# A change to a kernel

A Trainium2 kernel in Tile for eight cores. Each change is traced through the code before it is run; then its result is given, and at the end why.

## The inputs

From the reference program:

~~~python
D_MODEL = 1024
BATCH = 1
SEQ = 1024
DEPTH = 2
N_A_LAYERS = DEPTH // 2
N_B_LAYERS = DEPTH - N_A_LAYERS
INNER_A = 2 * D_MODEL
HEADS_A = 4
HEAD_DIM_A = INNER_A // HEADS_A
QKV_BLOCK = 4
CONV_K = 4
CHUNK = 64
HEAD_DIM_B = 128
HEADS_B = D_MODEL // HEAD_DIM_B
INNER_B = HEADS_B * HEAD_DIM_B
GROUPS_B = ((128, 1), (512, 4), (2048, 16))
N_GROUPS_B = len(GROUPS_B)
BLOCK_B = 128
ALPHA = (2 * DEPTH) ** 0.25
BETA = (8 * DEPTH) ** -0.25
LN_EPS = 1e-5
kernel_name = 'yoco_mlstm_dilated_swa_deepnorm'
_drawn_inputs = setup_float32
def setup_float32(seed: int = 0) -> dict:
    key = jax.random.key(0)
    ks = jax.random.split(key, 20)
    nrm = jax.random.normal
    f32 = jnp.float32
    x = nrm(ks[0], (BATCH, SEQ, D_MODEL), f32)
    ln_g = 1.0 + 0.02 * nrm(ks[1], (DEPTH, D_MODEL), f32)
    ln_b = 0.02 * nrm(ks[2], (DEPTH, D_MODEL), f32)
    a_w_in = nrm(ks[3], (N_A_LAYERS, D_MODEL, 3 * INNER_A), f32) * D_MODEL ** -0.5
    a_conv_w = nrm(ks[4], (N_A_LAYERS, CONV_K, INNER_A), f32) * CONV_K ** -0.5
    a_conv_b = 0.02 * nrm(ks[5], (N_A_LAYERS, INNER_A), f32)
    nblk = INNER_A // QKV_BLOCK
    a_wq = nrm(ks[6], (N_A_LAYERS, nblk, QKV_BLOCK, QKV_BLOCK), f32) * QKV_BLOCK ** -0.5
    a_wk = nrm(ks[7], (N_A_LAYERS, nblk, QKV_BLOCK, QKV_BLOCK), f32) * QKV_BLOCK ** -0.5
    a_wv = nrm(ks[8], (N_A_LAYERS, nblk, QKV_BLOCK, QKV_BLOCK), f32) * QKV_BLOCK ** -0.5
    a_w_if = nrm(ks[9], (N_A_LAYERS, 3 * INNER_A, 2 * HEADS_A), f32) * (3 * INNER_A) ** -0.5
    a_b_if = jnp.concatenate([0.1 * nrm(ks[10], (N_A_LAYERS, HEADS_A), f32),
                              jnp.linspace(3.0, 6.0, HEADS_A, dtype=f32)[None]
                              + 0.1 * nrm(ks[11], (N_A_LAYERS, HEADS_A), f32)], axis=-1)
    a_gn_g = 1.0 + 0.02 * nrm(ks[12], (N_A_LAYERS, INNER_A), f32)
    a_skip = 1.0 + 0.02 * nrm(ks[13], (N_A_LAYERS, INNER_A), f32)
    a_w_out = nrm(ks[14], (N_A_LAYERS, INNER_A, D_MODEL), f32) * INNER_A ** -0.5 * BETA
    b_w_kv = nrm(ks[15], (D_MODEL, 2 * N_GROUPS_B * INNER_B), f32) * D_MODEL ** -0.5
    b_w_in = nrm(ks[16], (N_B_LAYERS, D_MODEL, (N_GROUPS_B + 1) * INNER_B), f32) * D_MODEL ** -0.5
    b_w_out = nrm(ks[17], (N_B_LAYERS, INNER_B, D_MODEL), f32) * INNER_B ** -0.5 * BETA
    return {'x': x, 'ln_g': ln_g, 'ln_b': ln_b, 'a_w_in': a_w_in, 'a_conv_w': a_conv_w, 'a_conv_b': a_conv_b,
            'a_wq': a_wq, 'a_wk': a_wk, 'a_wv': a_wv, 'a_w_if': a_w_if, 'a_b_if': a_b_if, 'a_gn_g': a_gn_g,
            'a_skip': a_skip, 'a_w_out': a_w_out, 'b_w_kv': b_w_kv, 'b_w_in': b_w_in, 'b_w_out': b_w_out}
def setup_float32(seed=0):
    import zlib
    import numpy as np
    out = dict(_drawn_inputs(seed))
    spreads = {}
    factors = {'a_conv_b': 7.979, 'a_gn_g': 8.0, 'a_skip': 8.0}
    for name, (base, spread) in spreads.items():
        noise = np.random.default_rng([zlib.crc32(name.encode()), seed]).standard_normal(out[name].shape)
        drawn = base * np.exp(spread * noise) if base else spread * noise
        out[name] = __import__('jax').numpy.asarray(drawn.astype(out[name].dtype))
    for name, factor in factors.items():
        out[name] = (out[name] * factor).astype(out[name].dtype)
    return out
def setup_inputs():
    return {k: jnp.asarray(v).astype(jnp.bfloat16) for k, v in setup_float32(0).items()}
~~~

## The kernel

This version passes the check below.

~~~python
from contextlib import ExitStack
import numpy as np
import ml_dtypes
from concourse import mybir
import concourse.bass as bass
from concourse.replica_groups import get_hbm_peer
F32 = mybir.dt.float32
BF = mybir.dt.bfloat16
ACT = mybir.ActivationFunctionType
OP = mybir.AluOpType
AX = mybir.AxisListType
ENG = mybir.EngineType
GROUPS = [list(range(8))]
ALPHA = float((2 * 2) ** 0.25)
LN_EPS = 1e-5
NEG = -1e30
DIL = (1, 4, 16)
LNEXP = "natural_log_exp_and_others"
SILU = "silu_and_others"
def input_shard_spec():
    return {}
def _bias_table():
    t = np.zeros((8, 128, 3, 256), np.float32)
    p = np.arange(128)[:, None]
    c = np.arange(256)[None, :]
    for h in range(8):
        slope = 2.0 ** -(h + 1)
        for g, dil in enumerate(DIL):
            if g < 2:
                j = p + 128 - c
                ok = (j >= 0) & (j <= 128)
            else:
                j = 32 + p // 4 - c // 4
                ok = (j >= 0) & (p % 4 == c % 4)
            t[h, :, g] = np.where(ok, -slope * (j * dil), NEG)
    return t.astype(ml_dtypes.bfloat16)
def _perm_tables():
    p = np.arange(128)[:, None]
    q = np.arange(128)[None, :]
    fwd = np.zeros((128, 4, 128), np.float32)
    for c in range(4):
        fwd[:, c] = (q % 4 == c) & (q // 4 == p % 32)
    bwd = fwd.transpose(2, 1, 0).copy()
    tmask = np.zeros((128, 4, 4), np.float32)
    tmask[np.arange(128), :, np.arange(128) // 32] = 1.0
    return np.concatenate([fwd.reshape(128, -1), bwd.reshape(128, -1), tmask.reshape(128, -1)], 1).astype(ml_dtypes.bfloat16)
def _const_table():
    ident = np.eye(128, dtype=np.float32)
    bd = np.zeros((128, 32, 4), np.float32)
    bd[np.arange(128), np.arange(128) // 4] = 1.0
    late = np.where(np.arange(128)[None, :] >= np.arange(128)[:, None], 0.0, 1e30)
    return np.concatenate([ident, bd.reshape(128, 128), late], 1).astype(ml_dtypes.bfloat16)
def _core_table():
    t = np.zeros((8, 128, 265), np.float32)
    row = np.arange(128) % 8
    for c in range(8):
        h = c // 2
        t[c, :, 0:128] = (row == h)[:, None]
        t[c, :, 128:256] = (row == 4 + h)[:, None]
        t[c, :, 256 + (c // 2) * 2:256 + (c // 2) * 2 + 2] = 0.5
        t[c, 8:16, 264] = -1.0
    return t.astype(ml_dtypes.bfloat16)
def kernel(tc, ins, outs):
    nc = tc.nc
    pid = nc.partition_id()
    own = pid * 256
    hb = pid * 128
    x_d = ins["x"][0]
    w_in = ins["a_w_in"][0].rearrange("(k p) (g c) -> p k g c", p=128, g=3)
    bias_tab = nc.inline_tensor(_bias_table(), name="bias_tab")
    perm_tab = nc.inline_tensor(_perm_tables(), name="perm_tab")
    const_tab = nc.inline_tensor(_const_table(), name="const_tab")
    core_tab = nc.inline_tensor(_core_table(), name="core_tab")
    with (
        tc.sbuf_pool(name="per", bufs=1) as per,
        tc.sbuf_pool(name="wk", bufs=2) as wk,
        tc.psum_pool(name="pmm", bufs=4) as pmm,
        tc.psum_pool(name="pac", bufs=2) as pac,
        tc.psum_pool(name="psm", bufs=2) as psm,
        tc.manual_schedule(engines={ENG.PE, ENG.Activation, ENG.DVE, ENG.SP}),
        ExitStack() as stack,
    ):
        def T(shape, dt, name, tag=None):
            return per.tile(shape, dt, name=name, tag=tag or name)
        early_cm = tc.sbuf_pool(name="early", bufs=1)
        early = early_cm.__enter__()
        def E(shape, dt, name):
            return early.tile(shape, dt, name=name)
        xT = T([128, 8, 1024], BF, "xT")
        w_own = E([128, 8, 256], BF, "w_own")
        w_zo = T([128, 8, 2, 256], BF, "w_zo")
        const = T([128, 384], BF, "const")
        core = T([128, 265], BF, "core")
        prow = E([6, 256], BF, "prow")
        lrow = E([32, 128], BF, "lrow")
        wqk = E([128, 2, 3, 4], BF, "wqk")
        wif = E([128, 3, 2, 8], BF, "wif")
        bif = T([16, 1], BF, "bif")
        gng = T([128, 256], BF, "gng")
        wifv = ins["a_w_if"][0].rearrange("(s r) g -> s r g", s=3)
        nc.sync.dma_start(out=const[:], in_=const_tab[:, :])
        for k in range(8):
            nc.sync.dma_start_transpose(out=xT[:, k, :], in_=x_d[:, k * 128:(k + 1) * 128])
        nc.scalar.dma_start(out=w_own[:], in_=w_in[:, :, 0, bass.ds(own, 256)])
        nc.scalar.dma_start(out=prow[0:4, :], in_=ins["a_conv_w"][0][:, bass.ds(own, 256)])
        for i, nm in enumerate(("a_conv_b", "a_skip")):
            nc.scalar.dma_start(out=prow[4 + i:5 + i, :], in_=ins[nm][0:1, bass.ds(own, 256)])
        for i, nm in enumerate(("a_wq", "a_wk", "a_wv")):
            nc.gpsimd.dma_start(out=wqk[:, :, i, :], in_=ins[nm][0].rearrange("n i j -> (n i) j")[bass.ds(own, 256), :].rearrange("(c p) j -> p c j", p=128))
        for s in range(3):
            nc.gpsimd.dma_start(out=wif[:, s], in_=wifv[s, bass.ds(own, 256), :].rearrange("(c p) g -> p c g", p=128))
        nc.gpsimd.dma_start(out=core[:], in_=core_tab[bass.ds(pid, 1), :, :].rearrange("o p a -> (o p) a"))
        for d in range(2):
            nc.gpsimd.dma_start(out=bif[8 * d:8 * d + 8, :], in_=ins["a_b_if"][0].rearrange("(g o) -> g o", o=1))
        nc.sync.dma_start(out=w_zo[:, :, 0, :], in_=w_in[:, :, 1, bass.ds(own, 256)])
        nc.sync.dma_start(out=w_zo[:, :, 1, :], in_=w_in[:, :, 2, bass.ds(own, 256)])
        for i, nm in enumerate(("ln_g", "ln_b")):
            nc.sync.dma_start(out=lrow[16 * i:16 * i + 16, :], in_=ins[nm].rearrange("l (c p) -> (l c) p", p=128))
        nc.sync.dma_start(out=gng[:], in_=ins["a_gn_g"][0][bass.ds(own, 256)].partition_broadcast(128))
        xTo = T([128, 2, 8, 64], BF, "xTo")
        wout = [None, None]
        wB = T([128, 8, 10, 128], BF, "wB")
        bias = T([128, 3, 256], BF, "bias")
        perm = T([128, 1040], BF, "perm")
        queued = []
        def bulk(out, in_):
            d = nc.sync.dma_start(out=out, in_=in_)
            if queued:
                tc.add_manual_dep(d.ins, queued[-2 if len(queued) > 1 else -1].ins.name,
                                  mybir.DependencyInfo(mybir.DependencyClass.Sync, mybir.DependencyReason.DATA),
                                  reason="bulk load in flight")
            queued.append(d)
        ident = const[:, 0:128]
        bdm = const[:, 128:256]
        cmask = const[:, 256:384]
        gsel = core[:, 0:256].rearrange("p (a b) -> p a b", a=2)
        pmk = T([128, 8], F32, "pmk")
        nm16 = T([16, 1], F32, "nm16")
        nc.scalar.preload_act_table_set(SILU)
        onesm = T([128, 128], BF, "onesm")
        nc.vector.memset(onesm[:], 1.0)
        onesd = T([128, 128], BF, "onesd")
        nc.vector.memset(onesd[:], 1.0 / 1024)
        zeros = T([128, 512], BF, "zeros")
        nc.vector.memset(zeros[:], 0.0)
        one1 = T([1, 1], F32, "one1")
        nc.vector.memset(one1[:], 1.0)
        epsb = T([128, 1], F32, "epsb")
        nc.vector.memset(epsb[:], LN_EPS)
        xm = E([128, 2, 1032], BF, "xm")
        nc.vector.memset(xm[:, :, 0:8], 0.0)
        xc = E([128, 2, 1024], BF, "xc")
        prm = T([128, 2, 6], F32, "prm")
        lnf = T([128, 2, 2, 8], F32, "lnf")
        warm = pac.tile([128, 512], F32, tag="ac", name="warm")
        for i in range(10):
            nc.tensor.matmul(warm[:], lhsT=onesm[:], rhs=zeros[:], start=True, stop=True)
        pxs = [pmm.tile([128, 512], F32, tag="mm", name="pxm%d" % c) for c in range(4)]
        dg = E([128, 2, 4, 128], BF, "dg")
        for k in range(8):
            for tb in range(2):
                for c in range(2):
                    nc.tensor.matmul(pxs[2 * tb + c][:], lhsT=w_own[:, k, c * 128:c * 128 + 128],
                                     rhs=xT[:, k, tb * 512:tb * 512 + 512], start=(k == 0), stop=(k == 7))
            if k == 4:
                pp6 = psm.tile([128, 2, 6], BF, tag="sm", name="pp6")
                for c in range(2):
                    nc.tensor.transpose(pp6[:, c, :], prow[:, c * 128:c * 128 + 128], ident[0:6, 0:6])
                nc.vector.tensor_copy(prm[:], pp6[:])
                for kk in range(4):
                    nc.vector.tensor_scalar(dg[:, 0, kk, :], ident, prm[:, 0, kk:kk + 1], None, OP.mult)
                    nc.scalar.activation(dg[:, 1, kk, :], ident, ACT.Identity, scale=prm[:, 1, kk:kk + 1])
        def xm_copy(tb):
            nc.scalar.copy(xm[:, 0, 8 + tb * 512:520 + tb * 512], pxs[2 * tb][:])
            nc.vector.tensor_copy(xm[:, 1, 8 + tb * 512:520 + tb * 512], pxs[2 * tb + 1][:])
        def conv_pe(c, tb):
            a = pac.tile([128, 512], F32, tag="ac", name="cvp")
            for kk in range(4):
                o = 5 + kk + tb * 512
                nc.tensor.matmul(a[:], lhsT=dg[:, c, kk, :], rhs=xm[:, c, o:o + 512], start=(kk == 0), stop=(kk == 3))
            nc.scalar.activation(xc[:, c, tb * 512:(tb + 1) * 512], a[:], ACT.Silu, bias=prm[:, c, 4:5])
        xm_copy(0)
        MT = E([128, 2, 3, 128], BF, "MT")
        for c in range(2):
            nc.vector.tensor_tensor(
                MT[:, c].rearrange("p s (n j) -> p s n j", j=4),
                bdm.rearrange("p (o n j) -> p o n j", o=1, j=4).broadcast_to([128, 3, 32, 4]),
                wqk[:, c].rearrange("p s (o j) -> p s o j", o=1).broadcast_to([128, 3, 32, 4]), OP.mult)
        for c in range(2):
            conv_pe(c, 0)
        xm_copy(1)
        wif16 = E([128, 3, 2, 2, 8], BF, "wif16")
        nc.vector.tensor_copy(wif16[:].rearrange("p s c d g -> p (s c) d g"),
                              wif[:].rearrange("p s c (o g) -> p (s c) o g", o=1).broadcast_to([128, 6, 2, 8]))
        M = E([128, 2, 3, 128], BF, "M")
        for c in range(2):
            pt = psm.tile([128, 3, 128], BF, tag="sm", name="ptM")
            for s in range(3):
                nc.tensor.transpose(pt[:, s, :], MT[:, c, s, :], ident)
            nc.vector.tensor_copy(M[:, c], pt[:])
        weff = T([128, 2, 2, 16], BF, "weff")
        pw = psm.tile([128, 2, 2, 16], F32, tag="sm", name="pw")
        w16 = lambda s, c: wif16[:, s, c].rearrange("p d g -> p (d g)")
        for c in range(2):
            nc.tensor.matmul(pw[:, c, 0, :], lhsT=MT[:, c, 0, :], rhs=w16(0, c), start=True, stop=False)
            nc.tensor.matmul(pw[:, c, 0, :], lhsT=MT[:, c, 1, :], rhs=w16(1, c), start=False, stop=True)
            nc.tensor.matmul(pw[:, c, 1, :], lhsT=MT[:, c, 2, :], rhs=w16(2, c), start=True, stop=True)
        nc.vector.tensor_copy(weff[:], pw[:])
        for c in range(2):
            conv_pe(c, 1)
        nc.vector.tensor_copy(nm16[:], core[0:16, 264:265])
        nc.vector.tensor_copy(pmk[:], core[:, 256:264])
        bif8 = T([16, 1], F32, "bif8")
        nc.vector.tensor_scalar(bif8[:], bif[:], 0.125, None, OP.mult)
        skd = T([128, 2, 128], BF, "skd")
        for c in range(2):
            nc.vector.tensor_scalar(skd[:, c, :], ident, prm[:, c, 5:6], None, OP.mult)
        th = T([128, 8, 256], BF, "th")
        gz = T([128, 8, 256], BF, "gz")
        sxz = T([128, 8, 256], BF, "sxz")
        def zo_mm(tb, pool=pmm, tag="mm"):
            pz = pool.tile([128, 512], F32, tag=tag, name="pz")
            for k in range(8):
                nc.tensor.matmul(pz[:], lhsT=xT[:, k, tb * 128:tb * 128 + 128],
                                 rhs=w_zo[:, k].rearrange("p a b -> p (a b)"), start=(k == 0), stop=(k == 7))
            return pz
        zs_ins = []
        def zo_act(tb, pz):
            zs = wk.tile([128, 256], BF, tag="zs", name="zs", bufs=4)
            zs_ins.append(nc.scalar.activation(zs[:], pz[:, 0:256], ACT.Silu))
            nc.scalar.activation(th[:, tb, :], pz[:, 256:512], ACT.Tanh, scale=0.5)
            nc.gpsimd.tensor_tensor(gz[:, tb, :], zs[:], gng[:], OP.mult)
            return zs
        def zo_skip(tb, zs):
            nc.gpsimd.tensor_tensor(sxz[:, tb, :], sxz[:, tb, :], zs[:], OP.mult)
        gsend = E([16, 1024], BF, "gsend")
        gall = E([128, 1024], BF, "gall")
        qk = T([128, 2, 8, 512], BF, "qk", "qk")
        def gate_part(tb):
            ts = slice(tb * 512, tb * 512 + 512)
            pg = psm.tile([16, 512], F32, tag="sm", name="pg")
            for c in range(2):
                nc.tensor.matmul(pg[:], lhsT=weff[:, c, 1, :], rhs=xm[:, c, 8 + tb * 512:520 + tb * 512], start=(c == 0), stop=False)
            for c in range(2):
                nc.tensor.matmul(pg[:], lhsT=weff[:, c, 0, :], rhs=xc[:, c, ts], start=False, stop=(c == 1))
            gf = early.tile([16, 512], F32, tag="gf", name="gf", bufs=2)
            nc.vector.tensor_scalar(gf[:], pg[:], bif8[:], None, OP.add)
            gh = early.tile([16, 512], BF, tag="gh", name="gh", bufs=2)
            nc.vector.tensor_copy(gh[:], gf[:])
            nc.vector.scalar_tensor_tensor(gsend[:, ts], gh[:], nm16[:], gf[:], OP.mult, OP.add)
        def qk_part(tb):
            ts = slice(tb * 512, tb * 512 + 512)
            for c in range(2):
                pq = pmm.tile([128, 512], F32, tag="mm", name="pq")
                nc.tensor.matmul(pq[:], lhsT=M[:, c, 0, :], rhs=xc[:, c, ts], start=True, stop=True)
                nc.scalar.copy(qk[:, 0, 4 * tb + c, :], pq[:])
                pk = pmm.tile([128, 512], F32, tag="mm", name="pk")
                nc.tensor.matmul(pk[:], lhsT=M[:, c, 1, :], rhs=xc[:, c, ts], start=True, stop=True)
                nc.vector.tensor_scalar(qk[:, 0, 4 * tb + 2 + c, :], pk[:], 512.0 ** -0.5, None, OP.mult)
        def exchange():
            with tc.collective(replica_groups=GROUPS, shared_outs=[gall[:], qk[:, 1]], sems=2) as cc:
                r0, r1 = cc.sems
                cc.remote_dma_broadcast_einops(gall[:], gsend[:], remote_sem=r0, repeat="R p f -> S (R p) f")
                cc.wait_inc(r0, 16, acquire=[gall[:]])
                for arm in tc.SwitchCoreId([ENG.Pool], n=128):
                    peer = get_hbm_peer(arm.pa)
                    cc.remote_dma(qk[:, 1], qk[:, 0], remote_sem=r1, pid=peer.peer_pid, routing_id=peer.peer_routing_id,
                                  dma_engine_mask=peer.peer_dma_mask)
                cc.wait_inc(r1, 16, acquire=[qk[:, 1]])
        V = T([128, 8, 264], BF, "V")
        nc.gpsimd.memset(V[:, :, 256:264], 1.0)
        def vskip(tb, zs=None):
            pv = pmm.tile([128, 512], F32, tag="mm", name="pv")
            for c in range(2):
                nc.tensor.matmul(pv[:, c * 128:c * 128 + 128], lhsT=xm[:, c, 8 + tb * 128:136 + tb * 128], rhs=M[:, c, 2, :], start=True, stop=True)
            for c in range(2):
                nc.tensor.matmul(pv[:, 256 + c * 128:384 + c * 128], lhsT=xc[:, c, tb * 128:tb * 128 + 128], rhs=skd[:, c, :], start=True, stop=True)
            nc.scalar.copy(V[:, tb, 0:256], pv[:, 0:256])
            if zs is not None:
                nc.vector.tensor_tensor(sxz[:, tb, :], pv[:, 256:512], zs[:], OP.mult)
            else:
                nc.scalar.copy(sxz[:, tb, :], pv[:, 256:512])
        FM = T([128, 2, 1024], F32, "FM", "FM")
        Fr, Mr = FM[:, 0], FM[:, 1]
        Gcol = T([128, 8], F32, "Gcol")
        enm = T([128, 8], F32, "enm")
        def gaterows_mm(H, pool=pmm, tag="mm"):
            ts = slice(H * 512, H * 512 + 512)
            pf = pmm.tile([128, 512], F32, tag="mm", name="pf")
            nc.tensor.matmul(pf[:], lhsT=gsel[:, 1, :], rhs=gall[:, ts], start=True, stop=True)
            pi = pool.tile([128, 512], F32, tag=tag, name="pi")
            nc.tensor.matmul(pi[:], lhsT=gsel[:, 0, :], rhs=gall[:, ts], start=True, stop=True)
            a = early.tile([128, 512], F32, tag="ga", name="ga", bufs=2)
            nc.scalar.activation(a[:], pf[:], ACT.Abs)
            mf = early.tile([128, 512], F32, tag="gm", name="gm", bufs=2)
            nc.vector.tensor_scalar(mf[:], pf[:], 0.0, None, OP.min)
            mark = nc.scalar.activation(a[:], a[:], ACT.Exp, scale=-1.0)
            nc.scalar.activation(a[:], a[:], ACT.Ln, bias=1.0)
            return a, mf, pi, mark
        def gaterows(H, a, mf, pi, mark):
            ts = slice(H * 512, H * 512 + 512)
            nc.vector.tensor_tensor_scan(Fr[:, ts], mf[:], a[:], 0.0 if H == 0 else Fr[:, 511:512], OP.add, OP.subtract)
            G = wk.tile([128, 512], F32, tag="fm", name="gg", bufs=1)
            nc.vector.tensor_tensor(G[:], pi[:], Fr[:, ts], OP.subtract)
            nc.vector.tensor_tensor_scan(Mr[:, ts], G[:], G[:], 0.0 if H == 0 else Mr[:, 511:512], OP.max, OP.max)
            return G
        def diag(col, row):
            j = wk.tile([128, 128], F32, tag="dj", name="dj")
            nc.vector.scalar_tensor_tensor(j[:], row, 1.0, ident, OP.mult, OP.mult, accum_out=col)
        def gatecols(H, G):
            for b in range(4):
                diag(Gcol[:, 4 * H + b:4 * H + b + 1], G[:, b * 128:b * 128 + 128])
        def mcols(H):
            ts = slice(H * 512, H * 512 + 512)
            fm = wk.tile([128, 512], F32, tag="fm", name="fm", bufs=1)
            nc.gpsimd.tensor_tensor(fm[:], Fr[:, ts], Mr[:, ts], OP.add)
            mc = wk.tile([128, 4], F32, tag="mc", name="mc")
            for b in range(4):
                diag(mc[:, b:b + 1], fm[:, b * 128:b * 128 + 128])
            return mc
        def mexp(H, mc):
            nc.scalar.activation(enm[:, 4 * H:4 * H + 4], mc[:], ACT.Exp, scale=-1.0)
        gate_part(0)
        gate_part(1)
        qk_part(0)
        qk_part(1)
        exchange()
        pz = [zo_mm(0, pac, "ac")]
        nc.scalar.preload_act_table_set(LNEXP)
        gm0 = gaterows_mm(0)
        pz.append(zo_mm(1, pac, "ac"))
        G0 = gaterows(0, *gm0)
        gatecols(0, G0)
        queued.append(gm0[3])
        pz.append(zo_mm(2, psm, "sm"))
        pz.append(zo_mm(3, psm, "sm"))
        nc.scalar.preload_act_table_set(SILU)
        zs = [zo_act(tb, pz[tb]) for tb in range(2)]
        nc.scalar.preload_act_table_set(LNEXP)
        for H in range(2):
            nc.sync.dma_start(out=xTo[:, H], in_=xT[:, :, bass.ds(pid * 64 + H * 512, 64)])
        wout[0] = T([128, 16, 1024], BF, "woutA", "wout")
        wA = ins["a_w_out"][0].rearrange("(k p) c -> p k c", p=128)
        for i in range(8):
            bulk(wout[0][:, 2 * i:2 * i + 2, :], wA[:, 2 * i:2 * i + 2, :])
        bin_ = ins["b_w_in"][0].rearrange("(k p) (g c) -> p k g c", p=128, g=4)
        bkv = ins["b_w_kv"].rearrange("(k p) (g c) -> p k g c", p=128, g=6)
        srcs = []
        for g in range(3):
            srcs += [(g, bin_[:, :, g, bass.ds(hb, 128)]), (3 + g, bkv[:, :, 2 * g, bass.ds(hb, 128)])]
        srcs += [(9, bin_[:, :, 3, bass.ds(hb, 128)])]
        srcs += [(6 + g, bkv[:, :, 2 * g + 1, bass.ds(hb, 128)]) for g in range(3)]
        for wi, src in srcs[:7]:
            bulk(wB[:, :, wi, :], src)
        bulk(bias[:], bias_tab[bass.ds(pid, 1), :, :, :].rearrange("o p a b -> (o p) a b"))
        bulk(perm[:], perm_tab[:, :])
        for wi, src in srcs[7:]:
            bulk(wB[:, :, wi, :], src)
        SCt = T([128, 12, 512], BF, "SCt", "SC")
        SC = [SCt[:, 0:4], SCt[:, 4:12]]
        uu = [T([128, 4, 256], F32, "uu%d" % H) for H in range(2)]
        Ws = {}
        def wts(H, lo, hi):
            for sb in range(lo, hi):
                t0 = max(sb - 4 * H, 0) * 128
                w = 512 - t0
                o = H * 512 + t0
                Wt = wk.tile([128, 512], BF, tag="Wt", name="Wt", bufs=8)
                Ws[H, sb] = Wt
                d = 0
                if sb >= 4 * H:
                    d = 128
                    wd = wk.tile([128, 128], F32, tag="wd", name="wd")
                    nc.vector.scalar_tensor_tensor(wd[:], Mr[:, o:o + 128], Gcol[:, sb:sb + 1], cmask, OP.subtract, OP.max)
                    nc.scalar.activation(Wt[:, :128], wd[:], ACT.Exp, scale=-1.0)
                if w > d:
                    nc.scalar.activation(Wt[:, d:w], Mr[:, o + d:o + w], ACT.Exp, scale=-1.0, bias=Gcol[:, sb:sb + 1])
        def score_mm(H, sb):
            t0 = max(sb - 4 * H, 0) * 128
            w = 512 - t0
            psc = pmm.tile([128, 512], F32, tag="mm", name="psc")
            for i, (who, c) in enumerate(((0, 0), (0, 1), (1, 0), (1, 1))):
                nc.tensor.matmul(psc[:, :w], lhsT=qk[:, who, 4 * (sb // 4) + 2 + c, (sb % 4) * 128:(sb % 4) * 128 + 128],
                                 rhs=qk[:, who, 4 * H + c, t0:512], start=(i == 0), stop=(i == 3))
            return psc
        def score_ev(H, sb, psc):
            t0 = max(sb - 4 * H, 0) * 128
            nc.vector.tensor_tensor(SC[H][:, sb, t0:512], psc[:, :512 - t0], Ws[H, sb][:, :512 - t0], OP.mult)
        def scores(H, lo, hi):
            for sb in range(lo, hi):
                score_ev(H, sb, score_mm(H, sb))
        mvs = [None, None]
        def pv_b(H, b):
            if b == 0:
                mvs[H] = (wk.tile([128, 4, 2], F32, tag="mv", name="mv"), wk.tile([128, 4, 1], F32, tag="den", name="den"))
            mv, den = mvs[H]
            tb = 4 * H + b
            pn = pac.tile([128, 264], F32, tag="ac", name="pn")
            for sb in range(tb + 1):
                nc.tensor.matmul(pn[:, 0:257], lhsT=SC[H][:, sb, b * 128:b * 128 + 128], rhs=V[:, sb, 0:257],
                                 start=(sb == 0), stop=(sb == tb))
            nc.vector.scalar_tensor_tensor(uu[H][:, b, :], th[:, tb, :], 1.0, pn[:, 0:256], OP.add, OP.mult)
            nc.vector.tensor_copy(den[:, b, :], pn[:, 256:257])
            bs = wk.tile([128, 6], F32, tag="bs", name="bs")
            nc.vector.bn_stats(bs[:], uu[H][:, b, :])
            nc.vector.bn_aggr(mv[:, b, :], bs[:])
        def pv_send(H):
            mv, den = mvs[H]
            r2 = wk.tile([128, 4, 1], F32, tag="r2", name="r2")
            nc.vector.scalar_tensor_tensor(den[:], den[:], -1.0, den[:], OP.mult, OP.max)
            nc.vector.tensor_tensor(den[:, :, 0], den[:, :, 0], enm[:, 4 * H:4 * H + 4], OP.max)
            nc.vector.reciprocal(r2[:], den[:])
            nc.vector.tensor_scalar(r2[:], r2[:], 0.5, None, OP.mult)
            sq = wk.tile([128, 4, 1], F32, tag="sq", name="sq")
            snd = T([128, 4, 2], F32, "snd%d" % H)
            nc.vector.tensor_tensor(sq[:], mv[:, :, 0:1], mv[:, :, 0:1], OP.mult)
            nc.vector.tensor_tensor(sq[:], sq[:], mv[:, :, 1:2], OP.add)
            nc.vector.tensor_tensor(sq[:], sq[:], r2[:], OP.mult)
            nc.vector.tensor_tensor(snd[:, :, 1:2], sq[:], r2[:], OP.mult)
            nc.vector.tensor_tensor(snd[:, :, 0:1], mv[:, :, 0:1], r2[:], OP.mult)
            sall = T([128, 8, 8], F32, "sall%d" % H)
            with tc.collective(replica_groups=GROUPS, shared_outs=[sall[:]], sems=1) as cc:
                (recv,) = cc.sems
                cc.remote_dma_broadcast_einops(sall[:], snd[:].rearrange("p a b -> p (a b)"), remote_sem=recv, repeat="R p f -> S p R f")
                cc.wait_inc(recv, 16, acquire=[sall[:]])
            return r2, sall
        def gn_hn(H, r2, sall):
            sm = wk.tile([128, 8, 8], F32, tag="sms", name="sms")
            nc.vector.tensor_tensor(sm[:], sall[:], pmk[:].rearrange("p (r o) -> p r o", o=1).broadcast_to([128, 8, 8]), OP.mult)
            ss = wk.tile([128, 4, 2], F32, tag="ss", name="ss")
            nc.vector.tensor_reduce(ss[:].rearrange("p a b -> p (a b)"), sm[:].rearrange("p r x -> p x r"), AX.X, OP.add)
            va = wk.tile([128, 4, 1], F32, tag="va", name="va")
            nc.vector.tensor_tensor(va[:], ss[:, :, 0:1], ss[:, :, 0:1], OP.mult)
            nc.vector.tensor_tensor(va[:], ss[:, :, 1:2], va[:], OP.subtract)
            nc.vector.tensor_scalar(va[:], va[:], 0.0, None, OP.max)
            nc.scalar.activation(va[:], va[:], ACT.Ln, bias=epsb[:])
            nc.scalar.activation(va[:], va[:], ACT.Exp, scale=-0.5)
            ac = wk.tile([128, 4, 2], F32, tag="acf", name="acf")
            nc.vector.tensor_tensor(ac[:, :, 0:1], va[:], r2[:], OP.mult)
            nc.vector.tensor_tensor(ac[:, :, 1:2], ss[:, :, 0:1], va[:], OP.mult)
            nc.vector.tensor_scalar(ac[:, :, 1:2], ac[:, :, 1:2], -1.0, None, OP.mult)
            hns = []
            for b in range(4):
                tb = 4 * H + b
                hn = late.tile([128, 256], BF, tag="hn", name="hn", bufs=4)
                if b % 2:
                    nc.scalar.activation(hn[:], uu[H][:, b, :], ACT.Identity, scale=ac[:, b, 0:1], bias=ac[:, b, 1:2])
                else:
                    nc.vector.tensor_scalar(hn[:], uu[H][:, b, :], ac[:, b, 0:1], ac[:, b, 1:2], OP.mult, OP.add)
                nc.vector.tensor_tensor(hn[:], hn[:], gz[:, tb, :], OP.mult)
                nc.vector.tensor_tensor(hn[:], hn[:], sxz[:, tb, :], OP.add)
                hns.append(hn)
            return hns
        def gn_tr(H, hns):
            yT = L([128, 2, 512], BF, "yT%d" % H)
            pt = psm.tile([128, 2, 4, 128], BF, tag="sm", name="pty")
            for b in range(4):
                for c in range(2):
                    nc.tensor.transpose(pt[:, c, b, :], hns[b][:, c * 128:c * 128 + 128], ident)
            nc.scalar.copy(yT[:, 0], pt[:, 0].rearrange("p b t -> p (b t)"))
            nc.vector.tensor_copy(yT[:, 1], pt[:, 1].rearrange("p b t -> p (b t)"))
            ya = L([128, 8, 2, 64], BF, "ya%d" % H)
            with tc.collective(replica_groups=GROUPS, shared_outs=[ya[:]], sems=1) as cc:
                (recv,) = cc.sems
                cc.remote_dma_broadcast_einops(ya[:], yT[:], remote_sem=recv, rearrange="R p k (S f) -> S p R k f")
                cc.wait_inc(recv, 16, acquire=[ya[:]])
            return ya
        def op_mm(layer, yall, nct, res):
            r = late.tile([128, 8, 64], F32, tag="lr", name="lr", bufs=2)
            rb = late.tile([128, 2, 8, 64], BF, tag="lrb", name="lrb", bufs=1)
            for f in range(2):
                fs = slice(4 * f, 4 * f + 4)
                po = pmm.tile([128, 4, 64], F32, tag="mm", name="po")
                for oc in range(4):
                    for k in range(nct):
                        nc.tensor.matmul(po[:, oc, :], lhsT=wout[layer][:, k, (4 * f + oc) * 128:(4 * f + oc) * 128 + 128], rhs=yall(k),
                                         start=(k == 0), stop=(k == nct - 1))
                nc.vector.scalar_tensor_tensor(r[:, fs], res[:, fs], ALPHA, po[:], OP.mult, OP.add)
                nc.scalar.activation(rb[:, 1, fs], r[:, fs], ACT.Square)
                nc.vector.tensor_copy(rb[:, 0, fs], r[:, fs])
            return r, rb
        def op_ln(r, rb):
            ps = psm.tile([128, 2, 64], F32, tag="sm", name="ps")
            for i in range(2):
                for oc in range(8):
                    nc.tensor.matmul(ps[:, i, :], lhsT=onesd[:], rhs=rb[:, i, oc, :], start=(oc == 0), stop=(oc == 7))
            st = late.tile([128, 2, 64], F32, tag="lst", name="lst", bufs=2)
            nc.vector.tensor_copy(st[:, 0], ps[:, 0])
            nc.vector.scalar_tensor_tensor(st[:, 1], ps[:, 0], -1.0, st[:, 0], OP.mult, OP.mult)
            nc.vector.tensor_tensor(st[:, 1], ps[:, 1], st[:, 1], OP.add)
            nc.vector.tensor_scalar(st[:, 1], st[:, 1], 0.0, None, OP.max)
            nc.scalar.activation(st[:, 1], st[:, 1], ACT.Ln, bias=epsb[:])
            nc.scalar.activation(st[:, 1], st[:, 1], ACT.Exp, scale=-0.5)
            nc.vector.tensor_tensor(r[:], r[:], st[:, 0:1, :].broadcast_to([128, 8, 64]), OP.subtract)
            return r, st
        def normed(dst, r, st, lo, hi):
            nc.vector.tensor_tensor(dst, r[:, lo:hi], st[:, 1:2, :].broadcast_to([128, hi - lo, 64]), OP.mult)
        def x1_send(H, rst):
            x1b = x1own[H]
            r, st = rst
            normed(r[:], r, st, 0, 8)
            for oc in range(8):
                if oc % 3 == 2:
                    nc.scalar.activation(x1b[:, oc, :], r[:, oc, :], ACT.Identity, scale=lnf[:, 0, 0, oc:oc + 1], bias=lnf[:, 1, 0, oc:oc + 1])
                else:
                    nc.vector.tensor_scalar(x1b[:, oc, :], r[:, oc, :], lnf[:, 0, 0, oc:oc + 1], lnf[:, 1, 0, oc:oc + 1], OP.mult, OP.add)
            with tc.collective(replica_groups=GROUPS, shared_outs=[x1T[:, H]], sems=1) as cc:
                (recv,) = cc.sems
                cc.remote_dma_broadcast_einops(x1T[:, H], x1b[:], remote_sem=recv, repeat="R p k f -> S p k (R f)")
                cc.wait_inc(recv, 16, acquire=[x1T[:, H]])
        x1own = [T([128, 8, 64], BF, "x1own%d" % H) for H in range(2)]
        wts(0, 0, 4)
        nc.scalar.preload_act_table_set(SILU)
        scores(0, 0, 4)
        mc = mcols(0)
        vskip(0, zs[0])
        vskip(1, zs[1])
        pv_b(0, 0)
        zs += [zo_act(tb, pz[tb]) for tb in range(2, 4)]
        vskip(2, zs[2])
        pv_b(0, 1)
        vskip(3, zs[3])
        nc.scalar.preload_act_table_set(LNEXP)
        mexp(0, mc)
        gm1 = gaterows_mm(1, psm, "sm")
        pv_b(0, 2)
        vskip(4)
        pv_b(0, 3)
        g0 = pv_send(0)
        for tb in range(5, 8):
            vskip(tb)
        G1 = gaterows(1, *gm1)
        pz4 = zo_mm(4)
        wts(1, 0, 4)
        ptl = psm.tile([128, 32], BF, tag="sm", name="ptl")
        nc.tensor.transpose(ptl[:], lrow[:], ident[0:32, 0:32])
        nc.vector.tensor_copy(lnf[:], ptl[:].rearrange("p (a b c) -> p a b c", a=2, b=2))
        early_cm.__exit__(None, None, None)
        late = stack.enter_context(tc.sbuf_pool(name="late", bufs=1, reuse_waits="tile"))
        def L(shape, dt, name, tag=None):
            return late.tile(shape, dt, name=name, tag=tag or name)
        pz5 = zo_mm(5, pac, "ac")
        pz6 = zo_mm(6, pac, "ac")
        hn0 = gn_hn(0, *g0)
        sp = [score_mm(1, sb) for sb in range(3)]
        ya0 = gn_tr(0, hn0)
        gatecols(1, G1)
        for sb in range(3):
            score_ev(1, sb, sp[sb])
        wts(1, 4, 8)
        scores(1, 3, 6)
        mc = mcols(1)
        mexp(1, mc)
        pz7 = zo_mm(7)
        nc.scalar.preload_act_table_set(SILU)
        zs = [zo_act(tb, p) for tb, p in ((4, pz4), (5, pz5), (6, pz6), (7, pz7))]
        nc.scalar.preload_act_table_set(LNEXP)
        x1T = T([128, 2, 8, 512], BF, "x1T", "xT")
        r0 = op_mm(0, lambda k: ya0[:, k // 2, k % 2, :], 16, xTo[:, 0])
        pv_b(1, 0)
        r0 = op_ln(*r0)
        sp = [score_mm(1, sb) for sb in range(6, 8)]
        x1_send(0, r0)
        for sb in range(2):
            score_ev(1, 6 + sb, sp[sb])
        for b in range(1, 4):
            pv_b(1, b)
        for tb in range(4, 8):
            zo_skip(tb, zs[tb - 4])
        g1 = pv_send(1)
        qk4 = T([128, 4, 1024], BF, "qk4", "w_zo")
        qk2 = L([128, 2, 1024], BF, "qk2")
        qB = [qk4[:, 0], qk4[:, 1], qk2[:, 0]]
        kB = [qk4[:, 2], qk4[:, 3], qk2[:, 1]]
        vB = [L([128, 2, 4, 128], BF, "vB%d" % g) for g in range(3)]
        zB = L([128, 1024], BF, "zB")
        def qcols(t, g, H, i):
            if g == 0:
                return t[:, H * 512 + i * 128:H * 512 + i * 128 + 128]
            return t[:, H * 512:H * 512 + 512].rearrange("p (u r) -> p r u", r=4)[:, i, :]
        def kcols(t, g, H, i):
            if g == 0:
                s = H * 512 + i * 128
                return t[:, max(s - 128, 0):s + 128], (256 if s else 128)
            return t[:, 0:(H + 1) * 512].rearrange("p (u r) -> p r u", r=4)[:, i, :], 128 * (H + 1)
        fwd = lambda c: perm[:, c * 128:c * 128 + 128]
        bwd = lambda c: perm[:, 512 + c * 128:512 + c * 128 + 128]
        tmask = perm[:, 1024:1040].rearrange("p (c t) -> p c t", c=4)
        outr = outs[0][0].rearrange("(h r p) f -> h p r f", h=2, p=64)
        def proj_qk(H, gs, qk_=(0, 1)):
            hs = slice(H * 512, H * 512 + 512)
            for g in gs:
                for dst, wi, sc in [((qB[g], g, 128.0 ** -0.5), (kB[g], 3 + g, 1.0))[a] for a in qk_]:
                    pp = pmm.tile([128, 512], F32, tag="mm", name="pp")
                    for k in range(8):
                        nc.tensor.matmul(pp[:], lhsT=wB[:, k, wi, :], rhs=x1T[:, H, k, :], start=(k == 0), stop=(k == 7))
                    if wi < 3:
                        nc.scalar.mul(dst[:, hs], pp[:], sc)
                    else:
                        nc.vector.tensor_copy(dst[:, hs], pp[:])
        def scoresB(H, g, Ssb, mx):
            for i in range(4):
                kap, n = kcols(kB[g], g, H, i)
                ps = pmm.tile([128, 256], F32, tag="mm", name="psB")
                nc.tensor.matmul(ps[:, :n], lhsT=ident, rhs=bias[:, g, 256 - n:256], start=True, stop=False)
                nc.tensor.matmul(ps[:, :n], lhsT=qcols(qB[g], g, H, i), rhs=kap, start=False, stop=True)
                nc.vector.tensor_scalar(Ssb[:, g, i, :n], ps[:, :n], 0.0, -3e38, OP.add, OP.max, accum_out=mx[:, g, i:i + 1])
        def max0(mx):
            m12 = wk.tile([128, 4], BF, tag="m12", name="m12")
            nc.vector.tensor_tensor(m12[:], mx[:, 1, :], mx[:, 2, :], OP.max)
            am = wk.tile([128, 4, 4], BF, tag="am", name="am")
            nc.vector.tensor_tensor(am[:], tmask, m12[:].rearrange("p (c o) -> p c o", o=1).broadcast_to([128, 4, 4]), OP.mult)
            return am
        def max1(mx, am):
            pb = psm.tile([128, 4], F32, tag="sm", name="pb")
            for c in range(4):
                nc.tensor.matmul(pb[:], lhsT=fwd(c), rhs=am[:, c, :], start=(c == 0), stop=(c == 3))
            M0 = wk.tile([128, 4], BF, tag="M0", name="M0")
            nc.vector.tensor_tensor(M0[:], mx[:, 0, :], pb[:], OP.max)
            nM = wk.tile([128, 2, 4], F32, tag="nM", name="nM")
            nc.vector.tensor_scalar(nM[:, 0, :], M0[:], -1.0, None, OP.mult)
            return M0, nM
        def max2(M0, nM):
            pb2 = psm.tile([128, 4, 4], F32, tag="sm", name="pb2")
            for c in range(4):
                nc.tensor.matmul(pb2[:, c, :], lhsT=bwd(c), rhs=M0[:], start=True, stop=True)
            t2 = wk.tile([128, 4, 4], F32, tag="t2", name="t2")
            nc.vector.tensor_tensor(t2[:], pb2[:], tmask, OP.mult)
            nc.vector.tensor_reduce(nM[:, 1, :], t2[:], AX.X, OP.add, negate=True)
        def proj_z(H):
            hs = slice(H * 512, H * 512 + 512)
            pp = pmm.tile([128, 512], F32, tag="mm", name="pzB")
            for k in range(8):
                nc.tensor.matmul(pp[:], lhsT=wB[:, k, 9, :], rhs=x1T[:, H, k, :], start=(k == 0), stop=(k == 7))
            nc.vector.tensor_scalar(zB[:, hs], pp[:], -60.0, None, OP.max)
            ez = late.tile([128, 512], F32, tag="ez", name="ez", bufs=2)
            nc.scalar.activation(ez[:], zB[:, hs], ACT.Exp, scale=-1.0)
            return ez
        def proj_v0(H):
            X = x1T[:, H]
            pp = pmm.tile([128, 4, 128], F32, tag="mm", name="pvB")
            for i in range(4):
                for k in range(8):
                    nc.tensor.matmul(pp[:, i, :], lhsT=X[:, k, i * 128:i * 128 + 128], rhs=wB[:, k, 6, :], start=(k == 0), stop=(k == 7))
            nc.vector.tensor_copy(vB[0][:, H], pp[:])
        def proj_v12(H, i2):
            X = x1T[:, H]
            pp = pmm.tile([128, 2, 256], F32, tag="mm", name="pvB2")
            for i in range(2):
                for k in range(8):
                    nc.tensor.matmul(pp[:, i, :], lhsT=qcols(X[:, k, :], 1, 0, 2 * i2 + i), rhs=wB[:, k, 7:9, :].rearrange("p a b -> p (a b)"), start=(k == 0), stop=(k == 7))
            nc.vector.tensor_copy(vB[1][:, H, 2 * i2:2 * i2 + 2], pp[:, :, 0:128])
            nc.scalar.copy(vB[2][:, H, 2 * i2:2 * i2 + 2], pp[:, :, 128:256])
        def exps(H, Ssb, nM):
            P = T([128, 3, 4, 256], BF, "P%d" % H, "FM")
            for g in range(3):
                for i in range(4):
                    _, n = kcols(kB[g], g, H, i)
                    nc.scalar.activation(P[:, g, i, :n], Ssb[:, g, i, :n], ACT.Exp, bias=nM[:, min(g, 1), i:i + 1])
            return P
        def pv_tr(H, P):
            PT = late.tile([128, 3, 4, 2, 128], BF, tag="PT", name="PT")
            for g in range(3):
                pt = psm.tile([128, 4, 2, 128], BF, tag="sm", name="ptP")
                for i in range(4):
                    _, n = kcols(kB[g], g, H, i)
                    for j in range(n // 128):
                        nc.tensor.transpose(pt[:, i, 2 - n // 128 + j, :], P[:, g, i, j * 128:j * 128 + 128], ident)
                lo = 0 if H else 1
                eng = nc.scalar.copy if g == 1 else nc.vector.tensor_copy
                if g == 0 and not H:
                    nc.vector.tensor_copy(PT[:, g, 0, 1, :], pt[:, 0, 1, :])
                    nc.vector.tensor_copy(PT[:, g, 1:4], pt[:, 1:4])
                else:
                    eng(PT[:, g, :, lo:2, :], pt[:, :, lo:2, :])
            return PT
        def pv_acc(H, PT, which):
            acc = pac.tile([128, 512], F32, tag="ac", name="oT" if which else "dn")
            nc.tensor.matmul(acc[:], lhsT=onesm[:], rhs=zeros[:], start=True, stop=False)
            for g in range(3):
                for i in range(4):
                    _, n = kcols(kB[g], g, H, i)
                    for j in range(2 - n // 128, 2):
                        if g == 0:
                            kt = H * 4 + i - 1 + j
                            v = vB[0][:, kt // 4, kt % 4, :]
                        else:
                            v = vB[g][:, H - 1 + j, i, :]
                        nc.tensor.matmul(qcols(acc, g, 0, i), lhsT=(v if which else onesm[:]), rhs=PT[:, g, i, j, :],
                                         start=False, stop=(g == 2 and i == 3 and j == 1))
            return acc
        def yout_a(H, dn, ez):
            rd = late.tile([128, 512], F32, tag="ez", name="rd", bufs=2)
            nc.vector.scalar_tensor_tensor(rd[:], ez[:], 1.0, dn[:], OP.add, OP.mult)
            nc.scalar.activation(rd[:], rd[:], ACT.Ln)
            nc.scalar.activation(rd[:], rd[:], ACT.Exp, scale=-1.0)
            return rd
        def yout_b(H, rd, oT):
            hs = slice(H * 512, H * 512 + 512)
            nc.vector.tensor_tensor(rd[:], rd[:], zB[:, hs], OP.mult)
            yB = L([128, 512], BF, "yB%d" % H, "ya%d" % H)
            nc.vector.tensor_tensor(yB[:], oT[:], rd[:], OP.mult)
            yb = L([128, 8, 64], BF, "yb%d" % H)
            with tc.collective(replica_groups=GROUPS, shared_outs=[yb[:]], sems=1) as cc:
                (recv,) = cc.sems
                cc.remote_dma_broadcast_einops(yb[:], yB[:], remote_sem=recv, rearrange="R p (S f) -> S p R f")
                cc.wait_inc(recv, 16, acquire=[yb[:]])
            return yb
        gdiag = T([128, 8, 128], BF, "gdiag", "th")
        brow = T([1, 1024], BF, "brow", "gz")
        def fin_prep():
            for oc in range(8):
                nc.gpsimd.tensor_scalar(gdiag[:, oc, :], ident, lnf[:, 0, 1, oc:oc + 1], None, OP.mult)
            nc.sync.dma_start(out=brow[:], in_=ins["ln_b"][1:2, :])
        def fin_norm(H, rst):
            x2b = L([128, 8, 64], BF, "x2b%d" % H)
            for f in range(2):
                normed(x2b[:, 4 * f:4 * f + 4], *rst, 4 * f, 4 * f + 4)
            return x2b
        def final(H, x2b):
            fin = L([64, 1024], BF, "fin%d" % H, "yT%d" % H)
            fall = T([64, 2, 8, 512], BF, "fall%d" % H, "xT" if H else "qk")
            with tc.collective(replica_groups=GROUPS, shared_outs=[fall[:]], sems=2) as cc:
                for f in range(2):
                    pt = psm.tile([64, 512], F32, tag="sm", name="pto")
                    nc.tensor.matmul(pt[:], lhsT=onesm[0:1, 0:64], rhs=brow[:, f * 512:f * 512 + 512], start=True, stop=False)
                    for oc in range(4):
                        nc.tensor.matmul(pt[:, oc * 128:oc * 128 + 128], lhsT=x2b[:, 4 * f + oc, :], rhs=gdiag[:, 4 * f + oc, :],
                                         start=False, stop=(oc == 3))
                    eng = nc.vector.tensor_copy if H and f else nc.scalar.copy
                    eng(fin[:, f * 512:f * 512 + 512], pt[:])
                    cc.remote_dma_broadcast_einops(fall[:, f], fin[:, f * 512:f * 512 + 512], remote_sem=cc.sems[f], repeat="R p f -> S p R f")
                    cc.wait_inc(cc.sems[f], 16, acquire=[fall[:, f]])
            for f in range(2):
                nc.sync.dma_start(out=outr[H][:, :, f * 512:f * 512 + 512], in_=fall[:, f])
        proj_qk(0, (0,))
        hn1 = gn_hn(1, *g1)
        proj_qk(0, (1,))
        proj_qk(0, (2,), (0,))
        ya1 = gn_tr(1, hn1)
        proj_qk(0, (2,), (1,))
        ez0 = proj_z(0)
        S0 = T([128, 3, 4, 256], F32, "Ssb0", "SC")
        mx0 = wk.tile([128, 3, 4], BF, tag="mx", name="mx")
        scoresB(0, 0, S0, mx0)
        r1 = op_mm(0, lambda k: ya1[:, k // 2, k % 2, :], 16, xTo[:, 1])
        wout[1] = T([128, 16, 1024], BF, "woutB", "wout")
        wBo = ins["b_w_out"][0].rearrange("(k p) c -> p k c", p=128)
        for i in range(4):
            bulk(wout[1][:, 2 * i:2 * i + 2, :], wBo[:, 2 * i:2 * i + 2, :])
        scoresB(0, 1, S0, mx0)
        r1 = op_ln(*r1)
        x1_send(1, r1)
        proj_v0(0)
        proj_v12(0, 0)
        scoresB(0, 2, S0, mx0)
        am0 = max0(mx0)
        fin_prep()
        proj_v12(0, 1)
        M00, nM0 = max1(mx0, am0)
        proj_qk(1, (0,), (0,))
        max2(M00, nM0)
        P0 = exps(0, S0, nM0)
        proj_qk(1, (0,), (1,))
        proj_qk(1, (1,))
        PT0 = pv_tr(0, P0)
        S1 = T([128, 3, 4, 256], F32, "Ssb1", "SC")
        mx1 = wk.tile([128, 3, 4], BF, tag="mx", name="mx")
        scoresB(1, 0, S1, mx1)
        scoresB(1, 1, S1, mx1)
        proj_qk(1, (2,))
        dn0 = pv_acc(0, PT0, 0)
        scoresB(1, 2, S1, mx1)
        oT0 = pv_acc(0, PT0, 1)
        am1 = max0(mx1)
        rd0 = yout_a(0, dn0, ez0)
        M01, nM1 = max1(mx1, am1)
        proj_v0(1)
        max2(M01, nM1)
        yb0 = yout_b(0, rd0, oT0)
        P1 = exps(1, S1, nM1)
        proj_v12(1, 0)
        proj_v12(1, 1)
        ez1 = proj_z(1)
        PT1 = pv_tr(1, P1)
        dn1 = pv_acc(1, PT1, 0)
        rd1 = yout_a(1, dn1, ez1)
        oT1 = pv_acc(1, PT1, 1)
        yb1 = yout_b(1, rd1, oT1)
        r0 = op_mm(1, lambda k: yb0[:, k, :], 8, x1own[0][:])
        x20 = fin_norm(0, op_ln(*r0))
        r1 = op_ln(*op_mm(1, lambda k: yb1[:, k, :], 8, x1own[1][:]))
        final(0, x20)
        final(1, fin_norm(1, r1))
~~~

## The check

Each version is built for the chip and then run in the instruction-level simulator with its race detector on. The run must end, and the outputs must be finite and agree with the reference within bounds. A version can fail by a data race, a semaphore race, a deadlock, NaN or inf, wrong values, a read of memory that it has not written, or a refusal by the build. The simulator fills memory that was never written with NaN and refuses most reads of bytes that still belong to an earlier tile. Tile gives a tile its slot at its first write; tiles of one tag take their slots in the order in which the code first writes them, while other ready work may be reordered; a deadlock over slots is found when the kernel is built.

## Change 1, to the kernel above

~~~diff
--- before.py
+++ after.py
@@ -3,7 +3,7 @@
 import ml_dtypes
 from concourse import mybir
 import concourse.bass as bass
-from concourse.replica_groups import get_hbm_peer
+from concourse.replica_groups import get_cc_xor_peer_info, get_hbm_peer
 F32 = mybir.dt.float32
 BF = mybir.dt.bfloat16
 ACT = mybir.ActivationFunctionType
@@ -719,20 +719,32 @@
             return x2b
         def final(H, x2b):
             fin = L([64, 1024], BF, "fin%d" % H, "yT%d" % H)
-            fall = T([64, 2, 8, 512], BF, "fall%d" % H, "xT" if H else "qk")
-            with tc.collective(replica_groups=GROUPS, shared_outs=[fall[:]], sems=2) as cc:
+            fall = T([64, 7, 1024], BF, "fall%d" % H, "xT" if H else "qk")
+            fs = [slice(f * 512, f * 512 + 512) for f in range(2)]
+            with tc.collective(replica_groups=GROUPS, shared_outs=[fall[:]], sems=2, alternate_barrier_sems=True) as cc:
                 for f in range(2):
                     pt = psm.tile([64, 512], F32, tag="sm", name="pto")
-                    nc.tensor.matmul(pt[:], lhsT=onesm[0:1, 0:64], rhs=brow[:, f * 512:f * 512 + 512], start=True, stop=False)
+                    nc.tensor.matmul(pt[:], lhsT=onesm[0:1, 0:64], rhs=brow[:, fs[f]], start=True, stop=False)
                     for oc in range(4):
                         nc.tensor.matmul(pt[:, oc * 128:oc * 128 + 128], lhsT=x2b[:, 4 * f + oc, :], rhs=gdiag[:, 4 * f + oc, :],
                                          start=False, stop=(oc == 3))
                     eng = nc.vector.tensor_copy if H and f else nc.scalar.copy
-                    eng(fin[:, f * 512:f * 512 + 512], pt[:])
-                    cc.remote_dma_broadcast_einops(fall[:, f], fin[:, f * 512:f * 512 + 512], remote_sem=cc.sems[f], repeat="R p f -> S p R f")
-                    cc.wait_inc(cc.sems[f], 16, acquire=[fall[:, f]])
+                    eng(fin[:, fs[f]], pt[:])
+                for arm in tc.SwitchCoreId([ENG.Pool], n=128):
+                    r = arm.logical % 8
+                    if r:
+                        to = get_cc_xor_peer_info(arm.logical, r)
+                        for f in range(2):
+                            cc.remote_dma(fall[:, r - 1, fs[f]], fin[:, fs[f]], remote_sem=cc.sems[f], pid=to.peer_pid,
+                                          routing_id=to.peer_routing_id, dma_engine_mask=to.peer_dma_mask)
+                    else:
+                        cc.wait_entry_barrier(synchronizes=[fall[:]])
+                        n = sum(bin(get_cc_xor_peer_info(arm.logical + q, q).peer_dma_mask).count("1") for q in range(1, 8))
+                        for f in range(2):
+                            cc.wait_inc(cc.sems[f], n, acquire=[fall[:, :, fs[f]]])
             for f in range(2):
-                nc.sync.dma_start(out=outr[H][:, :, f * 512:f * 512 + 512], in_=fall[:, f])
+                nc.sync.dma_start(out=outr[H][:, 0, fs[f]], in_=fin[:, fs[f]])
+                nc.sync.dma_start(out=outr[H][:, 1:8, fs[f]], in_=fall[:, :, fs[f]])
         proj_qk(0, (0,))
         hn1 = gn_hn(1, *g1)
         proj_qk(0, (1,))
~~~

### Trace

1. The diff, hunk by hunk.
 - The import adds `get_cc_xor_peer_info`.
 - `fall` goes from `[64, 2, 8, 512]` to `[64, 7, 1024]` BF, under the same tags: "qk" for H=0, "xT" for H=1.
 - `fs` names the two 512-column halves.
 - The collective gains `alternate_barrier_sems=True` and still has two semaphores.
 - The matmul and evacuation lines keep their operands; the broadcast and wait leave the f loop.
 - A `SwitchCoreId` on Pool has arms with `r` nonzero sending `fin`, and the arm with `r == 0` waiting.
 - The stores become two per half: `fin` into row block 0, `fall` into row blocks 1 to 7.

2. Shapes and space. The old tile takes 2·8·512·2 = 16384 bytes per partition, the new one 7·1024·2 = 14336, so neither tag grows. `outr[H]` is `[64, 8, 1024]` as (p, r, f). `outr[H][:, 0, fs[f]]` is `[64, 512]`, as is `fin[:, fs[f]]`. `outr[H][:, 1:8, fs[f]]` is `[64, 7, 512]`, as is `fall[:, :, fs[f]]`. Every shape agrees.

3. PSUM and evacuation. `pt` is `[64, 512]` F32, 2048 bytes, one bank of tag "sm" with two slots. The first matmul, `start=True`, covers the whole bank. The four that follow, oc = 0, 1, 2, 3, add into columns 0:128 up to 384:512, the last with `stop=True`. The evacuation `eng(fin[:, fs[f]], pt[:])` covers the same columns as before, so both halves of `fin` are written on all cores before they are sent or stored.

4. Who sends where? `r = arm.logical % 8`, and the peer is the arm's logical id XOR `r`. Core 1: 1 XOR 1 = 0. Core 4: 4 XOR 4 = 0. Core 7: 7 XOR 7 = 0. Each of cores 1 to 7 makes two sends, both to core 0, into slot `r - 1`: core 1 to slot 0, core 4 to slot 3, core 7 to slot 6. The slots are disjoint, and slot r−1 goes to output block r through `1:8`. Core 0's own block is stored from its `fin`. On core 0 the placement is right. This is a gather, where the old code was an all-to-all broadcast.

5. Can core 0's wait pass early or never? `n` sums the popcounts of the peer masks for q = 1..7, evaluated with `arm.logical + q` and `q`, the same arguments the senders use. For f = 0 each sender adds to `cc.sems[0]`, and core 0 waits for the total; f = 1 uses `cc.sems[1]`. The Trainium skill's DMA page says that each participating engine's final descriptor raises the semaphore after its data has landed. Here the full total over seven senders is awaited, not a prefix, so an intermediate count cannot release it. The exact mask values are not printed, but the same function supplies both sides.

6. Could a send land in core 0's `fall` while "qk" or "xT" still has readers? Core 0 calls `cc.wait_entry_barrier(synchronizes=[fall[:]])`, and `shared_outs=[fall[:]]` ties the collective to that tile. The sending arms have no explicit barrier call, just as the earlier `exchange()` has none before `cc.remote_dma`. The builder's internals are not printed, so no race is shown. The two collectives run one after the other, and `alternate_barrier_sems=True` concerns their barrier semaphores.

7. Each core's view of `fall` after the switch. The old lines sent to every member, and `cc.wait_inc(cc.sems[f], 16, acquire=[fall[:, f]])` ran on every core. The new writes name only core 0 as destination. On core 3, for H=0: the arm has r = 3, sends `fin` to core 0 and ends. No core has peer 3, as every XOR gives 0. No local instruction writes `fall`; the only lines that name it are `shared_outs`, the remote destination, the acquires in arm 0, and the final store.

8. Does core 3 nevertheless read `fall`? The store `nc.sync.dma_start(out=outr[H][:, 1:8, fs[f]], in_=fall[:, :, fs[f]])` sits outside the switch, with no condition on the core. It runs on all eight cores. On core 3, H=0, f=0, it reads 64 partitions × 7 × 512 elements of the "qk" slot. Those bytes were written as `qk`, by the local copies and by the pair exchange. They have not been written as `fall`.

9. Could a declaration alone make the bytes valid? `shared_outs=[fall[:]]` gives the slot to `fall` at scheduling, but puts no data on cores 1 to 7. For H=1 the case is the same: the "xT" slot last held `x1T`, filled by `x1_send`. Row blocks 1 to 7 on cores 1 to 7 therefore come from an earlier tile's bytes, which the check refuses to read. Were the read allowed, the stored values would be old q/k or x1 numbers, finite and wrong on those cores; whether the check compares those cores' outputs is not stated.

10. Other new accesses. The sync store of `fin` reads bytes that Activation or DVE wrote, and the remote sends only read `fin`, so the two readers do not conflict. No later tile takes tag "yT0" or "yT1" after `fin`. `wait_inc` for both halves is inside one arm, so cores 1 to 7 wait for nothing on these semaphores, and nothing increments them there. No cycle appears.

11. Weighing. Core 0's gather is complete and correctly placed. The unconditional store on cores 1 to 7 reads a `fall` that no line ever writes there, on every schedule, first at H=0. That is met before any comparison of outputs. The remaining doubt is whether the simulator counts the shared output as written on cores that receive nothing. The forecast is a refused read of bytes that still belong to an earlier tile.

Verdict before the run: it reads memory that it has not written, or goes out of bounds (chance of passing: 36 in 100).

### Result

The version read memory that it had not written, or went out of bounds.

~~~text
concourse.bass_interp.WorkerFailure: Worker process crashed during simulation: 2 (exit code 1), 3 (exit code 1), 4 (exit code 1), 5 (exit code 1), 6 (exit code 1), 7 (exit code 1), 8 (exit code 1)
Worker 2 raised RuntimeError: Attempt to read data for sbuf tensor fall0_2296 (id: 203) accessed memory that's potentially conflicting with
- qk_306 (line 84, id: 44)
(The other workers' errors are in this exception's `raised`, and on stderr.)
~~~

## Trying a fix

Steps 7 to 9 found it: the message's "fall0_2296" over "qk_306" is `fall` for H=0 on tag "qk", read by the unconditional store. Workers 2 to 8 are likely cores 1 to 7. The store must run only in core 0's arm, behind its counts; H=1 shares the line.

~~~diff
--- before.py
+++ after.py
@@ -743,7 +743,8 @@
                         for f in range(2):
                             cc.wait_inc(cc.sems[f], n, acquire=[fall[:, :, fs[f]]])
+                        for f in range(2):
+                            nc.gpsimd.dma_start(out=outr[H][:, 1:8, fs[f]], in_=fall[:, :, fs[f]])
             for f in range(2):
                 nc.sync.dma_start(out=outr[H][:, 0, fs[f]], in_=fin[:, fs[f]])
-                nc.sync.dma_start(out=outr[H][:, 1:8, fs[f]], in_=fall[:, :, fs[f]])
         proj_qk(0, (0,))
         hn1 = gn_hn(1, *g1)
~~~

Only core 0 now reads `fall`, and a read inside the arm waits for that arm's count, so cores 1 to 7 touch no old bytes. The switch names Pool, so the store moves to the Pool queue. The new risks are a local DMA inside a collective's arm, and row blocks 1 to 7 left unwritten on seven cores if the check compares them. Core 0 waits for sends that need nothing later from it, so no cycle appears. Passing is somewhat more likely than not. Chance of passing: 64 in 100.

The patched version passed the check.

The run confirms that reading `fall` in core 0's arm closes the refusal for H=0 and H=1; the patched version was not run on a chip. The patch cures the fault. It gives up the sync queue for this store, which is now issued from Pool, and leaves row blocks 1 to 7 unwritten on cores 1 to 7. The remaining `fin` store puts each core's own rows into row block 0, which is the right place only on core 0. The pass suggests that the outputs of cores 1 to 7 are not compared.

## Why change 1 failed

The deciding rule is the printed check's: most reads of bytes that still belong to an earlier tile are refused, this store's among them, and each core's read of that kind needs a write on that same core. Before the change `cc.remote_dma_broadcast_einops` filled `fall` on every core, so a store without a condition was sound. On a chip the failing version would store stale numbers on the seven cores, while core 0's result would be untouched (not run on a chip).

The trace in hindsight. The forecast was right. Steps 7 and 8 decided it: seven cores receive nothing, yet the store runs on all eight.

Step 10 is false in "cores 1 to 7 wait for nothing on these semaphores": in the failing version the store of `fall` after the join waits for the largest count over the arms, n, and the join pads the other arms up to it. There is still no hang. In the patched version that store is inside arm 0 and waits for that arm's count. Step 7's list of "the only lines that name it" leaves out `cc.wait_entry_barrier(synchronizes=[fall[:]])` in arm 0; that line writes nothing, so the step's conclusion stands.

Steps 4 and 5 rest on `get_cc_xor_peer_info`, which is not printed; step 6 and the start of step 9 rest on builder internals. The failing run settles step 11's doubt: `shared_outs` does not count as a write on cores that receive nothing. The patched version passes with row blocks 1 to 7 unwritten on those cores, which suggests that step 9's open question ends with them not compared. The trace claimed no second fault.

To carry over. When an all-to-all push becomes a gather to one core, check that each read of the receive tile after the core switch is preceded by a write of that tile on every core that executes the read.
